# A change to a kernel

A Trainium2 kernel in Tile. Each change is traced through the code before it is run; then its result is given, and at the end why.

## The inputs

From the reference program:

~~~python
D_MODEL = 1024
BATCH = 1
SEQ = 256
DEPTH = 1
CHUNK = 64
D_MIX = 2 * D_MODEL
SSD_WIDTH = D_MIX // 2
SSD_HEAD_DIM = 64
SSD_HEADS = SSD_WIDTH // SSD_HEAD_DIM
SSD_GROUPS = 2
SSD_HPG = SSD_HEADS // SSD_GROUPS
SSD_STATE = 128
SSD_CONV = 4
SSD_CONV_CH = SSD_WIDTH + 2 * SSD_GROUPS * SSD_STATE
SC_WIDTH = D_MIX - SSD_WIDTH
SC_GROUP_DIM = 64
SC_GROUPS = SC_WIDTH // SC_GROUP_DIM
SC_CONV = 3
IN_COLS = SSD_WIDTH + SSD_CONV_CH + SSD_HEADS + 3 * SC_WIDTH
N_EXPERT_GROUPS = 4
EXPERTS_PER_GROUP = 8
N_EXPERTS = N_EXPERT_GROUPS * EXPERTS_PER_GROUP
TOP_K_IN_GROUP = 2
D_FF_EXPERT = D_MODEL // 2
EXPERT_BLOCK = 128
EPS = 1e-6
D_MIX_2 = D_MODEL
D_LRU = D_MIX_2 // 2
LRU_BLOCKS = 8
LRU_BLOCK = D_LRU // LRU_BLOCKS
CONV_WIDTH = 4
LRU_C = 8.0
GLA_HEADS = 4
GLA_DV = (D_MIX_2 - D_LRU) // GLA_HEADS
GLA_DK = GLA_DV // 2
GLA_K = GLA_HEADS * GLA_DK
GLA_V = GLA_HEADS * GLA_DV
GATE_RANK = 16
GATE_TAU = 16.0
D_FF = ((8 * D_MODEL // 3 + 255) // 256) * 256
def setup_inputs(seed=0):
    out = dict(first_inputs(seed))
    for name, value in second_inputs(seed + 1).items():
        if name != "x":
            out[name + "_2"] = value
    return out
def setup_inputs(seed=0):
    import zlib
    import numpy as np
    out = dict(_drawn_inputs(seed))
    spreads = {}
    factors = {'norm1_2': 2.931,
     'lru_ba_2': 42.729,
     'lru_bi_2': 33.63,
     'gla_b_alpha_2': 8.0,
     'gla_norm_2': 6.733,
     'norm2_2': 4.272,
     'final_norm_2': 7.755,
     'conv_b_2': 4.27}
    for name, (base, spread) in spreads.items():
        noise = np.random.default_rng([zlib.crc32(name.encode()), seed]).standard_normal(out[name].shape)
        drawn = base * np.exp(spread * noise) if base else spread * noise
        out[name] = __import__('jax').numpy.asarray(drawn.astype(out[name].dtype))
    for name, factor in factors.items():
        out[name] = (out[name] * factor).astype(out[name].dtype)
    return out
~~~

## The kernel

This version passes the check below. Parts that the changes do not touch are left out, as marked.

~~~python
from collections import deque
from contextlib import ExitStack
import concourse.bass as bass
import concourse.tile as tile
from concourse import mybir
from concourse._compat import with_exitstack
F32 = mybir.dt.float32
F32R = mybir.dt.float32r
I32 = mybir.dt.int32
BF16 = mybir.dt.bfloat16
AF = mybir.ActivationFunctionType
ALU = mybir.AluOpType
AX = mybir.AxisListType
PSUM = bass.MemoryType.PSUM
D = 1024
T = 256
# ... lines 17 to 28 left out
GAINS = 15
P2 = (4, 5, 6, 7, 8, 9, 10, 11, 12)
KT = 13
LATE = 1
PART = 6
# ... lines 34 to 39 stand in the diff
HTT = (250, 250, 251, 256)
NF = 22
MAGIC = float(0x5F3759DF)
LOG1P = (1.0, -0.4999990165233612, 0.3332996368408203, -0.24954134225845337, 0.1967593878507614,
         -0.15305590629577637, 0.10603651404380798, -0.056959498673677444, 0.01985144428908825,
# ... lines 45 to 54 left out
def kernel_body(ctx: ExitStack, tc: tile.TileContext, *aps, dbg=None, stage=9):
# ... lines 56 to 58 left out
    V, S, P, G = nc.vector, nc.scalar, nc.tensor, nc.gpsimd
# ... lines 60 to 62 left out
    const = ctx.enter_context(tc.tile_pool(name="const", bufs=1, reuse_waits="tile"))
# ... lines 64 to 68 left out
    pa = ctx.enter_context(ExitStack())
    work = pa.enter_context(tc.tile_pool(name="pa", bufs=1, reuse_waits="tile"))
    x_in = A["x"].rearrange("o (a p) d -> p (o a) d", p=128)
    h = big.tile([128, 2, D], F32, name="h")
# ... lines 73 to 78 left out
    iot = work.tile([128, 128], I32, name="iot")
    G.iota(iot, pattern=[[1, 128]], base=0, channel_multiplier=-1)
    ident = const.tile([128, 128], F32, name="ident")
    V.tensor_scalar(ident, iot, 0.0, None, op0=ALU.is_equal)
    identb = const.tile([128, 128], BF16, name="identb")
    V.tensor_scalar(identb, iot, 0.0, None, op0=ALU.is_equal)
    after = const.tile([128, 128], BF16, name="after")
# ... lines 86 to 89 left out
    V.tensor_scalar(strict, iot, 0.0, None, op0=ALU.is_gt)
    r1, r2 = Rows(), Rows()
    def gain_rows(nm, eng=None):
        t = big.tile([128, D], F32, name="gain", tag="gain", bufs=2)
        ap = A[nm]
        (eng or nc.sync).dma_start(t, bass.AP(tensor=ap.tensor, offset=ap.offset, ap=[[0, 128], [1, D]]))
# ... lines 96 to 139 left out
    def raw_rows(ap, k0, n=4):
        t = raw_tile([128, 4, D])
        nc.sync.dma_start(t[:, :n, :], wrows(ap, k0, n))
        return t
    rows1 = work.tile([128, 128], F32, name="rows1")
    rows2 = work.tile([128, 128], F32, name="rows2")
    S.activation(small.tile([128, 1], F32, name="one"), ones[:, 0:1], AF.Sqrt)
    gmr = work.tile([16, T], F32, name="gmr", tag="rr")[:8, :128]
    nc.scalar.dma_start(gmr, vec("norm_mix"))
    wdt = work.tile([128, 8, 16], F32, name="wdt")
# ... lines 150 to 154 left out
    alog = const.tile([128, 16], F32, name="alog")
    nc.gpsimd.dma_start(alog, bass.AP(tensor=A["a_log"].tensor, offset=A["a_log"].offset, ap=[[0, 128], [1, 16]]))
# ... lines 157 to 164 left out
    G.iota(wfirst, pattern=[[-1, NE]], base=NE, channel_multiplier=0, allow_small_or_imprecise_dtypes=True)
    slots = const.tile([128, 128], F32, name="slots")
    G.iota(slots, pattern=[[1, 128]], base=-FAR, channel_multiplier=0, allow_small_or_imprecise_dtypes=True)
# ... lines 168 to 179 left out
    def late_sel():
# ... lines 181 to 197 left out
    def rsqrt_of(v, y, tmp, steps=3):
        V.tensor_scalar(tmp.bitcast(I32), v.bitcast(I32), 1, None, op0=ALU.logical_shift_right)
        V.tensor_scalar(y.bitcast(I32), tmp.bitcast(I32), -1.0, MAGIC, op0=ALU.mult, op1=ALU.add)
        for _ in range(steps):
# ... lines 202 to 207 stand in the diff
        V.tensor_scalar(y.bitcast(I32), t.bitcast(I32), -1.0, MAGIC, op0=ALU.mult, op1=ALU.add)
        V.tensor_scalar(v, v, -0.5, None, op0=ALU.mult)
        for _ in range(3):
            for a in range(2):
# ... lines 212 to 214 left out
    def to_channels(src, tiles, hi, lo, quarters=((0, 0), (0, 1), (1, 0), (1, 1))):
        for a, n in quarters:
            pt = tiles(a, n)
            for kk in range(4):
                k = 4 * n + kk
                P.transpose(pt[:, kk, :], src[a][:, k * 128:(k + 1) * 128], ident)
            ks, ts = slice(4 * n, 4 * n + 4), slice(a * 128, (a + 1) * 128)
            S.activation(hi[:, ks, ts], pt, AF.Copy)
            V.tensor_tensor(lo[:, ks, ts], pt, hi[:, ks, ts].bitcast(F32), op=ALU.subtract)
# ... lines 224 to 229 left out
    def keep_warm(pool, n, tag="warm", bufs=1):
        p = pool.tile([128, 128], F32, name="warm", tag=tag, bufs=bufs)
        for _ in range(n):
            P.matmul(p, ones, ident, start=True, stop=True)
    def row_products(po, i, n, act, w, held, hold, order, done=None):
# ... lines 235 to 250 left out
        def tensor_tensor(self, *args, **kw):
            self.op = args, kw
# ... lines 253 to 255 left out
    def hilo(src, shape, bufs=4, parts=1):
# ... lines 257 to 261 left out
        for i in range(parts):
            r = slice(i * shape[0] // parts, (i + 1) * shape[0] // parts)
            S.activation(hv[:, r], src[:, r], AF.Copy)
        lo_on[0].tensor_tensor(lv, src, hv.bitcast(F32), op=ALU.subtract)
        return hv, lv
    def stacked(dst, src, n):
        S.activation(dst[:n], src, AF.Copy)
        V.tensor_tensor(dst[32:32 + n], src, dst[:n].bitcast(F32), op=ALU.subtract)
    def mm3(o, wh, wl, xh, xl, first, last):
        P.matmul(o, wh, xh, start=first, stop=False)
# ... lines 272 to 275 left out
    def at(i, f, *args):
        due.setdefault(i, []).append((f, args))
# ... lines 278 to 286 left out
    def run_units(units, ahead=2, ready=(), pool=lambda i: False):
        n = len(units)
        ready = list(ready)
        while len(ready) < min(ahead, n):
            ready.append(units[len(ready)][0]())
        prev = None
        for i in range(n):
            cur[0] = i
            lo_on[0] = G if pool(i + ahead) else V
            for f, args in pre.pop(i, []):
                f(*args)
            if len(ready) <= i + ahead < n:
                ready.append(units[i + ahead][0]())
            res = units[i][1](ready[i])
            ready[i] = None
            if prev:
                prev()
            for f, args in due.pop(i, []):
                f(*args)
            prev = (lambda f=units[i][2], r=res: f(r)) if units[i][2] else None
        lo_on[0] = V
        cur[0] = n
        if prev:
            prev()
        while due or pre:
            cur[0] = min([*due, *pre])
            for f, args in pre.pop(cur[0], []) + due.pop(cur[0], []):
                f(*args)
# ... lines 315 to 317 left out
    def softplus_parts(x, dst, u):
        S.activation(u, x, AF.Abs)
        S.activation(u, u, AF.Exp, scale=-1.0)
# ... lines 321 to 323 left out
        S.activation(dst, o, AF.Copy, scale=w(n - 1))
# ... lines 325 to 328 left out
    EW, EP = {}, {}
# ... lines 330 to 333 left out
    odd = [(0, "g"), (2, "u")]
    part = (PART, "g")
    for t in odd:
        eloads.remove(t)
    def load_parts(e, m, parts):
        src = (wg if m == "g" else wu)[e].rearrange("(k p) c -> p k c", p=128)
        for t, k0, n in parts:
            nc.sync.dma_start(t, src[:, k0:k0 + n, :])
            for i in range(0, n, 2):
                EP[e, (0 if m == "g" else 4) + (k0 + i) // 2] = t[:, i:i + 2, :]
    def load_expert():
        if eloads:
            e, m = eloads.popleft()
            t = EW[e, m] = raw_tile([128, 4, D] if m == "d" else [128, 8, 512])
            src = {"g": wg, "u": wu, "d": wd}[m][e].rearrange("(k p) c -> p k c", p=128)
            n = (4 if m == "d" else 8) // (4 if e == NE - 1 else 1)
            if (e, m) == part:
                nc.sync.dma_start(t[:, 2:, :], src[:, 2:, :])
                return
            for k in range(0, t.shape[1], n):
                nc.sync.dma_start(t[:, k:k + n, :], src[:, k:k + n, :])
# ... lines 355 to 385 left out
    def piece_split(e, j):
        src = EP[e, j] if (e, j) in EP else EW[e, "g" if j < 4 else "u"][:, 2 * (j % 4):2 * (j % 4) + 2, :]
        return hilo(src, (2, 512))
    wo = A["w_out"][0]
    psum_a = ExitStack()
# ... lines 391 to 397 stand in the diff
                  ("z0", 0), ("z1", 512), (2, None), (3, None), (0, None), (1, None)])
    def load_next():
        if pend:
            nm, c0 = pend.popleft()
            R[nm] = raw_cols("w_in", c0, 4 if nm == "bc" else 1) if c0 is not None else raw_rows(wo, 4 * nm)
        else:
            load_expert()
    for i in range(RING):
        if i == 3:
            late_loads()
        load_next()
    with ExitStack() as pp:
# ... lines 410 to 415 stand in the diff
        P.transpose(pt, gmr, ident[:8, :8])
        V.tensor_copy(gm, pt)
        early = []
        for i, (a, n) in enumerate(N_MAJOR):
            pt = psp.tile([128, 4, 128], F32, name="tp", tag="tp", bufs=4)
# ... lines 421 to 427 left out
            for kk in range(4):
                k = 4 * n + kk
                V.scalar_tensor_tensor(hnl[:, k, ts], pt[:, kk, :], gm[:, k:k + 1], hnh[:, k, ts].bitcast(F32),
                                       op0=ALU.mult, op1=ALU.subtract)
        for i in range(2):
            lo_on[0] = G if i else V
# ... lines 434 to 440 stand in the diff
                V.scalar_tensor_tensor(junk[:, a, ns], h[:, a, ns], 1.0, h[:, a, ns], op0=ALU.mult, op1=ALU.mult,
                                       accum_out=sq4[:, a, n:n + 1])
            else:
                S.activation(junk[:, a, ns], h[:, a, ns], AF.Square, accum_out=sq4[:, a, n:n + 1])
        V.tensor_tensor(v, sq4[:, :, 0], sq4[:, :, 1], op=ALU.add)
        V.tensor_scalar(v, v, 1.0 / D, EPS, op0=ALU.mult, op1=ALU.add)
# ... lines 447 to 450 left out
        V.tensor_tensor(t, y, y, op=ALU.mult)
        V.tensor_tensor(t, t, v, op=ALU.mult)
        V.scalar_tensor_tensor(y, t, 1.5, y, op0=ALU.add, op1=ALU.mult)
        dg = work.tile([128, 2, 128], F32, name="dg", tag="sq", bufs=2)
        across(y, dg)
    ps = psum_a.enter_context(tc.tile_pool(name="psA", bufs=1, space=PSUM, reuse_waits="tile"))
    sums = ps.tile([64, T], F32, name="sums")
    def scale_rows():
        p = ps.tile([128, T], F32, name="tp", tag="tp")
        P.matmul(p, ones, dg.rearrange("p a b -> p (a b)"), start=True, stop=True)
        S.activation(rsb, p, AF.Copy)
    def col_unit(src, c0, after, m=128, tag="mm", lo_last=False):
        def sp():
            return hilo(src()[:, :, c0:c0 + m], (8, m))
        def mm(w):
            o = ps.tile([128, T], F32, name="mm", tag=tag, bufs={"mm": 3, "op": 2, "pp": 2}.get(tag, 1))
            if lo_last:
                for k in range(8):
                    P.matmul(o[:m], w[0][:, k, :], hnh[:, k, :], start=(k == 0), stop=False)
                    P.matmul(o[:m], w[0][:, k, :], hnl[:, k, :], start=False, stop=False)
                for k in range(8):
                    P.matmul(o[:m], w[1][:, k, :], hnh[:, k, :], start=False, stop=(k == 7))
                return o
            for k in range(8):
                mm3(o[:m], w[0][:, k, :], w[1][:, k, :], hnh[:, k, :], hnl[:, k, :], k == 0, k == 7)
            return o
        return sp, mm, after
    def narrow(src):
        w = split.tile([128, 1024], F32R, name="hi", tag="hi", bufs=4)[:, :384].rearrange("p (k c) -> p k c", k=8)
        V.memset(w[:, :, 16:32].bitcast(F32), 0.0)
        S.activation(w[:, :, 0:16], src, AF.Copy)
        V.tensor_tensor(w[:, :, 32:48], src, w[:, :, 0:16].bitcast(F32), op=ALU.subtract)
        return w
    def narrow_unit(src, after, tag="mm"):
# ... lines 485 to 493 left out
        return (lambda: narrow(src())), mm, after
    dtx = work.tile([16, T], F32, name="dtx")
    ac = work.tile([16, T], F32, name="ac")
    ach = work.tile([64, T], F32R, name="ach")
    nega = work.tile([128, 16], F32, name="nega")
    tmaj = work.tile([128, 5, 16], F32, name="tmaj")
    ts32 = [work.tile([128, 2, 16], F32, name=f"ts{i}") for i in range(3)]
    V.memset(ach.bitcast(F32), 0.0)
    def turned(dst_shape, rows):
        n = rows.shape[0]
        pt = ps.tile(dst_shape, F32, name="tp", tag="tp")
# ... lines 505 to 507 left out
    def turned_back(tok, n):
        pt = ps.tile([16, T], F32, name="tp", tag="tp")
        for b in range(2):
            P.transpose(pt[:n, b * 128:(b + 1) * 128], tok[:, b, :n], ident)
        return pt
    def after_dt(o):
        S.activation(dtx, o[32:48], AF.Copy)
        V.tensor_tensor(dtx, dtx, o[:16], op=ALU.add)
# ... lines 516 to 525 stand in the diff
        V.scalar_tensor_tensor(tmaj[:, 0:2, :], ts32[0], 0.0, ts32[1], op0=ALU.max, op1=ALU.add)
        V.scalar_tensor_tensor(ts32[2], tmaj[:, 0:2, :], -1.0, nega[:, None, :].to_broadcast([128, 2, 16]),
                               op0=ALU.mult, op1=ALU.mult)
        later(1, dt_d)
    def dt_d():
        pt = turned_back(ts32[2], 16)
# ... lines 532 to 535 left out
    def dt_e():
        S.activation(ach[0:16, :], ac, AF.Copy)
        V.tensor_tensor(ach[32:48, :], ac, ach[0:16, :].bitcast(F32), op=ALU.subtract)
# ... lines 539 to 542 left out
    def turn_rows(rows, cols, r0, n):
        tr = ps.tile([128, 128], F32, name="tp", tag="tp")
        P.transpose(tr[:, :n], rows[r0:r0 + n, :], ident[r0:r0 + n, r0:r0 + n])
        V.tensor_copy(cols[:, r0:r0 + n], tr[:, :n])
    def after_xbc(dst, t):
        def f(o):
            x = work.tile([128, T], F32, name="cx", tag="sq", bufs=2)
            S.activation(x, o, AF.Copy)
            def scale():
                G.tensor_tensor(x, x, rsb, op=ALU.mult)
            def taps():
                acc = work.tile([128, T], F32, name="cacc", bufs=2)
                conv_taps(acc, x, lambda j: cols1[:, c_cw + 12 * j + t:c_cw + 12 * j + t + 1], 4)
                later(1, lambda: S.activation(dst, acc, AF.Silu, bias=cols1[:, c_cb + t:c_cb + t + 1]))
            at(2, scale) if cur[0] < 2 else scale()
            later(1, taps)
            if t == 11 or t in (3, 7):
                load_next()
        return f
    cb = work.tile([128, 2, 384], F32, name="cb")
    def do_cb(g):
        p = ps.tile([128, 384], F32, name="tp", tag="tp")
        P.matmul(p[:, 0:256], bc[:, g, 0:128], bc[:, 2 + g, :], start=True, stop=True)
        P.matmul(p[:, 256:384], bc[:, g, 128:256], bc[:, 2 + g, 128:256], start=True, stop=True)
        S.activation(cb[:, g, :], p, AF.Copy)
    xdt = {}
    def do_xdt(j):
        if j == 0:
            xdt["t"] = work.tile([128, 2, D], F32, name="xdt", tag="xdt")
        p = ps.tile([128, 2, 128], F32, name="tp", tag="tp")
        for b in range(2):
            P.transpose(p[:, b, :], xs[:, j, b * 128:(b + 1) * 128], ident)
        for b in range(2):
            V.tensor_tensor(xdt["t"][:, b, j * 128:(j + 1) * 128].rearrange("p (h c) -> p h c", h=2),
# ... lines 577 to 579 left out
    def do_decay(j):
        e = work.tile([128, 2, 384], F32, name="ed", bufs=2)
        for i in range(2):
            hd = 2 * j + i
            p = ps.tile([128, 384], F32, name="acb", tag="acb", bufs=2)
# ... lines 585 to 589 left out
            for b, r in enumerate((2, 4, 3)):
                s = slice(b * 128, (b + 1) * 128)
                S.activation(e[:, i, s], p[:, s], AF.Exp, bias=tmaj[:, r, hd:hd + 1])
# ... lines 593 to 595 left out
    def do_y(j):
        e = E.pop(j)
        p = ps.tile([128, T], F32, name="yp", tag="yp")
        for i in range(2):
            c = slice(j * 128 + i * 64, j * 128 + (i + 1) * 64)
            P.matmul(p[i * 64:(i + 1) * 64, :], xdt["t"][:, 0, c], e[:, i, 0:256], start=True, stop=False)
            P.matmul(p[i * 64:(i + 1) * 64, 128:256], xdt["t"][:, 1, c], e[:, i, 256:384], start=False, stop=True)
        V.scalar_tensor_tensor(xs[:, j, :], xs[:, j, :], dskip[:, j:j + 1], p, op0=ALU.mult, op1=ALU.add)
    def do_ysq(j):
        sq = work.tile([128, T], F32, name="sq", bufs=2)
        S.activation(sq, xs[:, j, :], AF.Square)
# ... lines 607 to 610 left out
                rows_rstd(sums[32:34, :], 2, 512, "ssd")
        later(1, sm)
    def after_z(j):
        def f(o):
            z = work.tile([128, T], F32, name="cacc", bufs=2)
# ... lines 616 to 622 stand in the diff
                load_next()
        return f
    sst = {}
    def rows_rstd(src, n, c, key):
        v = work.tile([16, T], F32, name="rr", tag="rr")
        sst[key] = hl = work.tile([64, T], F32R, name="hl", tag="hl")
        V.memset(hl.bitcast(F32), 0.0)
# ... lines 630 to 636 stand in the diff
        later(2, end)
    def do_ssd_scale(g):
        p = ps.tile([128, T], F32, name="tp", tag="tp")
        P.matmul(p, sel[:, g:g + 1].to_broadcast([64, 128]), sst["ssd"], start=True, stop=True)
        for j in range(4 * g, 4 * g + 4):
            V.scalar_tensor_tensor(xs[:, j, :], xs[:, j, :], cols1[:, c_ssdn + j:c_ssdn + j + 1], p,
                                   op0=ALU.mult, op1=ALU.mult)
    def make_selb():
        sst["selb"] = selb = work.tile([64, D], F32R, name="selb", tag="bc")
# ... lines 646 to 652 stand in the diff
            V.scalar_tensor_tensor(sc[:, i, :], sc[:, i, :], cols1[:, c_scn + i:c_scn + i + 1], p[:, i - j, :],
                                   op0=ALU.mult, op1=ALU.mult)
    scc = {}
    def after_c(j):
        def f(o):
            if j % 4 == 0:
                scc["t"] = work.tile([128, 4, T], F32, name="scc", tag="scc")
            V.tensor_tensor(scc["t"][:, j % 4, :], o, rsb, op=ALU.mult)
# ... lines 661 to 663 left out
    def after_v(j):
        def f(o):
            u = scc["t"][:, j % 4, :]
            V.tensor_tensor(u, u, o, op=ALU.mult)
            G.tensor_tensor(u, u, rsb, op=ALU.mult)
            later(2, lambda: G.tensor_tensor(sc[:, j, :], sc[:, j, :], rsb, op=ALU.mult))
            later(1, conv_taps, sc[:, j, :], u,
# ... lines 671 to 674 left out
    def after_b(j):
        def f(o):
            V.tensor_tensor(sc[:, j, :], sc[:, j, :], o, op=ALU.mult)
# ... lines 678 to 681 left out
    def do_scsq(j):
        sq = work.tile([128, T], F32, name="sq", bufs=2)
        S.activation(sq, sc[:, j, :], AF.Square)
        def sm():
            P.matmul(sums[0:16, :], half[:, 14 - 2 * j:30 - 2 * j], sq, start=(j == 0), stop=(j == 7))
            if j == 7:
                rows_rstd(sums[0:16, :], 16, 64, "sc")
        later(1, sm)
# ... lines 690 to 696 stand in the diff
        for nm, mk in (("c", after_c), ("v", after_v), ("b", after_b)):
            units += [col_unit(src(f"{nm}{hf}"), i * 128, mk(hf * 4 + i)) for i in range(4)]
# ... lines 699 to 705 stand in the diff
                                   op=ALU.mult))
# ... lines 707 to 724 stand in the diff
        if g == 0:
            yhi[m] = work.tile([128, 8, T], F32R, name="yhi", tag=("hnh", "xdt")[m])
            if m == 0:
                lo = work.tile([128, 8, T], F32R, name="ylo", tag="hnl")
                ylo[0, 0], ylo[0, 1] = lo[:, 0:4, :], lo[:, 4:8, :]
        if m == 1:
            ylo[1, g] = work.tile([128, 4, T], F32R, name="ylo", tag=("scc", "bc")[g])
# ... lines 732 to 738 stand in the diff
        V.tensor_tensor(h[:, a, ns], h[:, a, ns], po[a, n], op=ALU.add)
        if a:
            for b in ROUTE[n]:
                early.append(piece_split(*b[1:])) if b[0] == "s" else route(*b)
    ROUTE = [[(0, 0), (0, 1)], [("s", 0, 2), (1, 0), (0,), (1, 1), (1,)]]
    ROUTED = {}
    def route(a, n=None):
        if not ROUTED:
            ROUTED["h"] = work.tile([128, 8, T], F32, name="hT", tag="xdt")
        hT = ROUTED["h"]
        if n is None:
            L = ROUTED[a] = ps.tile([128, 36], F32, name="L", tag="acb", bufs=2)
# ... lines 751 to 753 left out
        pt = ps.tile([128, 4, 128], F32, name="tp", tag=("mm", "tp", "mm", "yp")[2 * a + n], bufs=(3, 1, 3, 1)[2 * a + n])
# ... lines 755 to 761 left out
    def row_unit(k, i):
        def sp():
            return hilo(R[k // 4][:, k % 4:k % 4 + 1, :], (1, D))
        def mm(w):
            if i == 0:
                for a, n, tag, bufs in ((0, 0, "acb", 2), (0, 1, "acb", 2), (1, 0, "yp", 1), (1, 1, "mm", 3)):
                    po[a, n] = ps.tile([128, 512], F32, name="po", tag=tag, bufs=bufs)
            row_products(po, i, 16, (yhi[k // 8][:, k % 8, :], ylo[k // 8, k % 8 // 4][:, k % 4, :]), w, held, 2, A_MAJOR,
                         add_rows)
            if i % 4 == 3:
                load_next()
# ... lines 773 to 786 stand in the diff
    pa.close()
    dump("h1", h)
    if stage == 1:
        psum_a.close()
        return
# ... lines 792 to 802 left out
    xn = mo.tile([128, 2, D], F32, name="xnf")
    rkm = mo.tile([128, 2, NE], F32, name="rkm")
    gt = mo.tile([128, 2, NE], F32, name="gtd")
    cnti = mo.tile([1, NE], I32, name="cnti")
    cmax = mo.tile([1, 1], I32, name="cmax")
    mx_stack = ExitStack()
    mx = mx_stack.enter_context(tc.tile_pool(name="mx", bufs=1, reuse_waits="tile"))
    mr_stack = ExitStack()
    more_raw(mr_stack.enter_context(tc.tile_pool(name="mr", bufs=1, reuse_waits="tile")), 2)
    for _ in range(2):
        load_expert()
    XS = {}
    for a in range(2):
        G.tensor_tensor(xn[:, a, :], h[:, a, :], gains[0], op=ALU.mult)
    sq = mx.tile([128, D], F32, name="sq", tag="xse0")
    for a in range(2):
        S.activation(sq, h[:, a, :], AF.Square, accum_out=ss[:, a:a + 1])
    load_parts(*odd[1], [(mx.tile([128, 4, 512], F32, name="rawx", tag="xse1"), 0, 4)] +
               [(big.tile([128, 2, 512], F32, name="rawx", tag="gain", bufs=2), k, 2) for k in (4, 6)])
    load_parts(*part, [(mx.tile([128, 2, 512], F32, name="rawq"), 0, 2)])
    v, rs, t = [small.tile([128, 2], F32, name=n) for n in "vyt"]
    G.tensor_scalar(v, ss, 1.0 / D, EPS, op0=ALU.mult, op1=ALU.add)
    S.activation(t, v, AF.Sqrt)
    S.activation(small.tile([128, 1], F32, name="one"), ones[:, 0:1], AF.Exp)
# ... lines 827 to 830 left out
    def rstd():
        V.reciprocal(rs, t)
        G.tensor_tensor(t, rs, rs, op=ALU.mult)
        G.tensor_tensor(t, t, v, op=ALU.mult)
        G.tensor_scalar(t, t, -0.5, 1.5, op0=ALU.mult, op1=ALU.add)
        G.tensor_tensor(rs, rs, t, op=ALU.mult)
# ... lines 837 to 853 left out
    def rank():
# ... lines 855 to 857 left out
        keep_warm(ps, WARM2, "tp")
# ... lines 859 to 882 left out
    for a in range(2):
        V.tensor_tensor(ex[:, a, :], gl[a], mg[:, a, :].to_broadcast([128, 4]), op=ALU.subtract)
    V.tensor_tensor(d, m2, m1, op=ALU.subtract)
    for a in range(2):
        S.activation(ex[:, a, :], ex[:, a, :], AF.Exp, scale=rs[:, a:a + 1], accum_out=gw[:, a, :])
        S.activation(d[:, a, :], d[:, a, :], AF.Exp, scale=rs[:, a:a + 1])
    S.activation(small.tile([128, 1], F32, name="one"), ones[:, 0:1], AF.Silu)
# ... lines 890 to 895 left out
        V.tensor_scalar(g1, d, 1.0, None, op0=ALU.add)
        V.tensor_tensor(g1, g1, gw, op=ALU.mult)
        V.reciprocal(g1, g1)
        V.tensor_tensor(g2, g1, d, op=ALU.mult)
# ... lines 900 to 904 left out
    with ExitStack() as pp:
# ... lines 906 to 933 left out
        def gather(g, hf):
# ... lines 935 to 947 left out
            src = p.rearrange("p k (e c) -> p k e c", e=4)
# ... lines 949 to 1143 left out
        ps = pp.enter_context(tc.tile_pool(name="psE", bufs=1, space=PSUM, reuse_waits="tile"))
# ... lines 1145 to 1182 left out
        run_units([piece(e, j) for e in range(NE) for j in range(8)], ready=early, pool=lambda i: i in EPOOL)
# ... lines 1184 to 1189 left out
    with ExitStack() as pc:
        hnh, hnl = X2["hi"], X2["lo"]
        mix = ExitStack()
        mw = mix.enter_context(tc.tile_pool(name="mw", bufs=1, reuse_waits="tile"))
        rsb = mw.tile([128, T], F32, name="rsb")
# ... lines 1195 to 1215 left out
        ps = psm.enter_context(tc.tile_pool(name="psC", bufs=1, space=PSUM, reuse_waits="tile"))
# ... lines 1217 to 1243 left out
        def after_lx(t):
            def f(o):
# ... lines 1246 to 1250 left out
                def first():
# ... lines 1252 to 1263 left out
            p = ps.tile([128, 2, T], F32, name="tp", tag="tq")
# ... lines 1265 to 1307 left out
        def after_z(o):
            z1 = za[:16, 0, :]
            V.tensor_tensor(z1, o[32:48], rsb[32:48], op=ALU.mult)
            V.tensor_tensor(zs, o[:16], rsb[:16], op=ALU.mult)
            V.tensor_tensor(zs, zs, z1, op=ALU.add)
            later_pre(1, zf)
        def zf():
            Z["p"] = p = ps.tile([128, 2, T], F32, name="tp", tag="tp")
# ... lines 1316 to 1318 left out
        def zexp():
# ... lines 1320 to 1322 left out
            S.activation(zu, zu, AF.Exp, scale=-1.0)
            S.activation(small.tile([128, 1], F32, name="one"), ones[:, 0:1], AF.Sigmoid)
            poly = log1p_steps(zu, za)
            def steps(n):
                for _ in range(n):
# ... lines 1328 to 1333 left out
        def la():
            V.scalar_tensor_tensor(zb, zb, 0.0, za, op0=ALU.min, op1=ALU.subtract)
# ... lines 1336 to 1339 left out
            V.tensor_tensor(za.rearrange(c4, c=4), be.to_broadcast([128, 2, 4, 64]), bv, op=ALU.subtract)
            later(2, lambda: [S.activation(za, za, AF.Exp, scale=1.0 / 16),
                              S.activation(eb.unsqueeze(3), be, AF.Exp, scale=1.0 / 16)])
# ... lines 1343 to 1347 left out
        def after_k(j):
            return lambda o: V.tensor_tensor(kd[:, j, :], o, rsb, op=ALU.mult)
        def after_q(j):
            def f(o):
                V.scalar_tensor_tensor(qs[:, j, :], o, 0.125, rsb, op0=ALU.mult, op1=ALU.mult)
# ... lines 1353 to 1355 left out
        def k_turn():
            p = ps.tile([128, 2, 256], F32, name="tp", tag="tp")
# ... lines 1358 to 1362 left out
        def v_unit(i):
            def sp():
                return hilo(R2["v"][:, 2 * i:2 * i + 2, :], (2, 512))
            def mm(w):
                if i == 0:
                    Z["v"] = [ps.tile([128, 512], F32, name="op", tag="op", bufs=2) for _ in range(2)]
# ... lines 1369 to 1375 left out
            def af(_):
# ... lines 1377 to 1382 left out
        def update(c):
            r = slice((c % 2) * 64, (c % 2) * 64 + 64)
            p = ps.tile([128, 2, 128], F32, name="tp", tag="tp")
# ... lines 1386 to 1397 left out
        def scores(a):
            sT[a] = mw.tile([128, 4, 128], F32, name="sT", tag=("zu", "za")[a])
            ts = slice(a * 128, (a + 1) * 128)
            for s in range(2):
                p = ps.tile([128, 2, 128], F32, name="sc", tag=("tq", "ss")[s])
# ... lines 1403 to 1407 left out
        def after_g(hd):
            def f(o):
                if hd % 2 == 0:
                    Z["sg", hd // 2] = mw.tile([128, 2, T], F32, name="sg", tag=("wab0", "wab1")[hd // 2])
                V.tensor_tensor(Z["sg", hd // 2][:, hd % 2, :], o, rsb, op=ALU.mult)
# ... lines 1413 to 1418 left out
        def og_gate():
            for i in range(2):
                o = Z["og", i]
                G.tensor_tensor(o, o, Z["sg", i], op=ALU.mult)
# ... lines 1423 to 1445 left out
        def gla_norm0():
            Z["nv"] = mw.tile([4, T], F32, name="nv", tag="zs")
            S.activation(Z["nv"], Z["ss"], AF.Copy, scale=1.0 / 128)
            Z["nr"] = mw.tile([64, T], F32R, name="nr", tag="cmask")
            G.memset(Z["nr"].bitcast(F32), 0.0)
        def gla_norm1():
            p = ps.tile([128, 2, 4], F32, name="tp", tag="tp")
            for b in range(2):
# ... lines 1454 to 1467 stand in the diff
                P.transpose(p[:, b * 128:(b + 1) * 128], n3[1][:, b, :], ident)
            stacked(Z["nr"], p, 4)
        def gla_scale(i):
            Z["bn", i] = p = ps.tile([128, 2, T], F32, name="bn", tag=("tp", "tq")[i])
# ... lines 1472 to 1474 left out
        def gla_split(i):
# ... lines 1476 to 1482 left out
            V.tensor_tensor(lo, o, hi.bitcast(F32), op=ALU.subtract)
            act[i] = hi, lo
        po = {}
        def rows_mm(k, n_k, act_, w, tags, hold, order, done):
            if k == 0:
                for i, (a, n, _) in enumerate(HALF):
# ... lines 1489 to 1491 left out
        def mixed(a, n):
            ns = slice(n * 512, (n + 1) * 512)
            if not x3:
                x3.extend(X2["mw2"].tile([128, D], F32, name="x3", tag=t) for t in ("gl", "vt"))
            V.tensor_tensor(h[:, a, ns], h[:, a, ns], po[a, n], op=ALU.add)
            (V if a else G).tensor_tensor(x3[a][:, ns], h[:, a, ns], gains[2][:, ns], op=ALU.mult)
            for b in TURN3.get((a, n), ()):
                to_channels(x3, lambda a, n: ps.tile([128, 4, 128], F32, name="tp", tag=("tp", "tq", "ss", "mm")[2 * a + n],
                                                     bufs=(1, 1, 1, 3)[2 * a + n]), hnh, hnl, [b])
        x3 = []
        def row_unit2(k):
# ... lines 1503 to 1510 left out
            return (lambda: hilo(R2["wo", k // 4][:, k % 4:k % 4 + 1, :], (1, D))), mm, None
# ... lines 1512 to 1515 left out
        units = [narrow_unit(lambda: wz2, from_scale(after_z), tag="ss")]
        units += [col_unit(src2("kq"), 256 + j * 128, from_scale(after_k(j))) for j in range(2)]
        units += [col_unit(src2("kq"), j * 128, from_scale(after_q(j)), tag=("mm", "op")[j])
                  for j in range(2)]
        units += [col_unit(src2("lx"), t * 128, after_lx(t), tag="mm" if t else "op") for t in range(4)]
        units += [v_unit(i) for i in range(4)]
        units += [col_unit(src2("lg"), t * 128, after_lg(t)) for t in range(4)]
        units += [col_unit(src2("g"), t * 128, after_g(t)) for t in range(4)]
        units += [row_unit2(i) for i in range(8)]
# ... lines 1525 to 1554 left out
        at_pre(SCALE, lambda: across_mm(dg, rsb, ps.tile([128, T], F32, name="rsp", tag="tq")))
# ... lines 1556 to 1560 left out
        for j in range(2):
            at(len(units) - 2 + j, lambda j=j: early3.append(hilo(R2["fi", 0][:, :, j, 0:128], (8, 128))))
        run_units(units, ready=early2, pool=lambda i: i in P2)
# ... lines 1564 to 1566 left out
        late = pc.enter_context(tc.tile_pool(name="late", bufs=1, reuse_waits="tile"))
        xn = late.tile([128, 2, D], F32, name="xn3")
        rsb = late.tile([128, T], F32, name="rsb3")
        dg = late.tile([128, 2, 128], F32, name="dg3")
        junk = late.tile([128, 512], F32, name="junk")
        def squares():
            for a, n, ns in HALF:
                S.activation(junk, h[:, a, ns], AF.Square, accum_out=X2["sh"][:, a, n:n + 1])
        def mean_rstd():
            V.tensor_tensor(v1, X2["sh"][:, :, 0], X2["sh"][:, :, 1], op=ALU.add)
            V.tensor_scalar(v1, v1, 1.0 / D, EPS, op0=ALU.mult, op1=ALU.add)
            rstd_chain(v1, y1, t2)
        with ExitStack() as pp:
# ... lines 1580 to 1582 left out
            def gate_unit(f):
                def after(o):
                    t = sgf[f] = late.tile([128, T], F32, name="sgf", bufs=3)
                    V.tensor_tensor(t, o, rsb, op=ALU.mult)
                    def silu():
                        S.activation(t, t, AF.Silu)
                        G.tensor_tensor(t, t, rsb, op=ALU.mult)
                    (later(1, silu) if f else silu())
                return col_unit(lambda: R2["fi", f // 2][:, :, 0, :], (f % 2) * 128, after if f > 1 else lambda o: at(SCALE3, after, o),
                                tag="pp" if f == 2 else "mm")
            def up_unit(f):
# ... lines 1594 to 1601 left out
                return col_unit(lambda: R2["fi", f // 2][:, :, 1, :], (f % 2) * 128, after, tag="pp" if f == 1 else "mm")
            def act_split(f, t):
# ... lines 1604 to 1606 left out
                V.tensor_tensor(lo, t, hi.bitcast(F32), op=ALU.subtract)
# ... lines 1608 to 1610 left out
            def final(a, n):
# ... lines 1612 to 1614 left out
                S.activation(junk, h[:, a, ns], AF.Square, accum_out=(s0, s1)[n])
# ... lines 1616 to 1631 left out
            units = []
# ... lines 1633 to 1666 left out
~~~

## The check

Each version is built for the chip and then run in the instruction-level simulator with its race detector on. The run must end, and the outputs must be finite and agree with the reference within bounds. A version can fail by a data race, a semaphore race, a deadlock, NaN or inf, wrong values, a read of memory that it has not written, or a refusal by the build. The simulator fills memory that was never written with NaN and refuses most reads of bytes that still belong to an earlier tile. Tile gives a tile its slot at its first write; tiles of one tag take their slots in the order in which the code first writes them, while other ready work may be reordered; a deadlock over slots is found when the kernel is built. The race detector takes semaphore waits and drains, with what follows from them, as order. Queue order serves between TensorE's matmuls and transposes, except in the row-tile case below; on another engine it does not order a compute instruction's write after an earlier compute instruction's read, whatever the distance. It also counts as data races, when nothing orders them, two engines on one PSUM bank and 32-partition quadrant, reads included; two matmuls from different row tiles of one tiling mode into one bank and quadrant; and two Pool instructions in which different Q7 cores both read or both write the same 16 partitions, the cores being counted from each operand's start partition. A wait on an engine's compute instruction covers its earlier compute instructions. Most reads of SBUF or PSUM bytes last written under another tensor's name are refused, padding included.

## Change 1, to the kernel above

~~~diff
--- before.py
+++ after.py
@@ -34,6 +34,11 @@
 LEAD = 5
 DOWN0 = (3, 4, 5, 6)
 WARM2 = 4
+LOP = ()
+NRP = ()
+SCS = (42, 42, 44, 45)
+SPL = (43, 46)
+POOL_A = ()
 W0 = 5
 W1 = 8
 EPOOL = ()
@@ -202,6 +207,15 @@
             V.scalar_tensor_tensor(tmp, y, -0.5, y, op0=ALU.mult, op1=ALU.mult)
             V.tensor_tensor(tmp, tmp, v, op=ALU.mult)
             V.scalar_tensor_tensor(y, tmp, 1.5, y, op0=ALU.add, op1=ALU.mult)
+    def rsqrt_pool(v, y, t):
+        V.tensor_scalar(t.bitcast(I32), v.bitcast(I32), 1, None, op0=ALU.logical_shift_right)
+        V.tensor_scalar(y.bitcast(I32), t.bitcast(I32), -1.0, MAGIC, op0=ALU.mult, op1=ALU.add)
+        G.tensor_scalar(v, v, -0.5, None, op0=ALU.mult)
+        for _ in range(3):
+            G.tensor_tensor(t, y, y, op=ALU.mult)
+            G.tensor_tensor(t, t, v, op=ALU.mult)
+            G.tensor_scalar(t, t, 1.5, None, op0=ALU.add)
+            G.tensor_tensor(y, y, t, op=ALU.mult)
     HALF = [(a, n, slice(n * 512, (n + 1) * 512)) for a in range(2) for n in range(2)]
     def rstd_chain(v, y, t):
         V.tensor_scalar(t.bitcast(I32), v.bitcast(I32), 1, None, op0=ALU.logical_shift_right)
@@ -391,7 +405,7 @@
     xs = work.tile([128, 8, T], F32, name="xs")
     sc = work.tile([128, 8, T], F32, name="sc", tag="sc")
     bc = work.tile([128, 4, T], F32, name="bc", tag="bc")
-    rsb = work.tile([128, T], F32, name="rsb")
+    junk = work.tile([128, 2, D], F32, name="xsq", tag="xdt")
     R = {}
     pend = deque([("bc", 2048), ("xs0", 1024), ("xs1", 1536),
                   ("c0", 3600), ("v0", 4624), ("b0", 2576), ("c1", 4112), ("v1", 5136), ("b1", 3088),
@@ -410,6 +424,7 @@
         psp = pp.enter_context(tc.tile_pool(name="psA0", bufs=1, space=PSUM, reuse_waits="tile"))
         hnh = work.tile([128, 8, T], F32R, name="hnh", tag="hnh")
         hnl = work.tile([128, 8, T], F32R, name="hnl", tag="hnl")
+        rsb = work.tile([128, T], F32, name="rsb")
         keep_warm(psp, W0)
         gm = cols1[:, c_nm:c_nm + 8]
         pt = psp.tile([128, 8], F32, name="gp", tag="gp")
@@ -434,7 +449,6 @@
             early.append(hilo(R["bc"][:, :, i * 128:i * 128 + 128], (8, 128), parts=2))
         lo_on[0] = V
         keep_warm(psp, W1)
-        junk = work.tile([128, 2, D], F32, name="xsq", tag="xdt")
         sq4, v, y = [small.tile([128, 2, 2], F32, name="sq4")] + [small.tile([128, 2], F32, name=n) for n in "vy"]
         for a, n, ns in HALF:
             if n:
@@ -516,10 +530,10 @@
         V.tensor_tensor(dtx, dtx, rsb[:16], op=ALU.mult)
         V.tensor_scalar(dtx, dtx, dtv[:, 0:1], None, op0=ALU.add)
     def dt_a():
-        S.activation(nega, alog, AF.Exp)
         V.tensor_copy(ts32[0], turned([128, 2, 16], dtx))
         later(1, dt_b)
     def dt_b():
+        S.activation(nega, alog, AF.Exp)
         softplus_parts(ts32[0], ts32[1], ts32[2])
         later(1, dt_c)
     def dt_c():
@@ -616,7 +630,7 @@
             V.tensor_tensor(z, o, rsb, op=ALU.mult)
             S.activation(z, z, AF.Silu)
             def gate():
-                V.tensor_tensor(xs[:, j, :], xs[:, j, :], z, op=ALU.mult)
+                (G if j < 6 else V).tensor_tensor(xs[:, j, :], xs[:, j, :], z, op=ALU.mult)
                 later(1, do_ysq, j)
             later(j < 7, gate)
             if j % 4 == 3:
@@ -630,7 +644,8 @@
         S.activation(v[:n], src, AF.Copy, scale=1.0 / c)
         def mid():
             V.tensor_scalar(ts32[0][:, :, :n], turned([128, 2, 16], v[:n])[:, :, :n], EPS, None, op0=ALU.add)
-            rsqrt_of(ts32[0][:, :, :n], ts32[1][:, :, :n], ts32[2][:, :, :n])
+            x, y, t = [i[:, :, :n] for i in ts32]
+            (rsqrt_pool if key in NRP else rsqrt_of)(x, y, t)
         def end():
             stacked(hl, turned_back(ts32[1], n)[:n], n)
         later(1, mid)
@@ -646,7 +661,8 @@
         G.tensor_copy(selb.rearrange("p (h c) -> p h c", h=16),
                       sel.bitcast(F32).unsqueeze(2).to_broadcast([64, 16, 64]))
     def do_sc_scale(j):
-        p = ps.tile([128, 2, T], F32, name="acb", tag="acb", bufs=2)
+        tag = ("acb", "acb", "tp", "tp")[j // 2]
+        p = ps.tile([128, 2, T], F32, name="scb", tag=tag, bufs=2 if tag == "acb" else 1)
         for i in range(2):
             P.matmul(p[:, i, :], sst["selb"][:, (j + i) * 128:(j + i + 1) * 128], sst["sc"], start=True, stop=True)
         for i in range(j, j + 2):
@@ -690,7 +706,7 @@
     def src(nm):
         return lambda: R[nm]
     gains = []
-    units = [col_unit(src("bc"), t * 128, after_xbc(bc[:, t, :], 8 + t), lo_last=(t < 2)) for t in range(4)]
+    units = [col_unit(src("bc"), t * 128, after_xbc(bc[:, t, :], 8 + t), lo_last=(t < 3)) for t in range(4)]
     units.append(narrow_unit(lambda: wdt, after_dt))
     units += [col_unit(src(f"xs{t // 4}"), (t % 4) * 128, after_xbc(xs[:, t, :], t)) for t in range(8)]
     for hf in range(2):
@@ -699,7 +715,7 @@
     units += [col_unit(src(f"z{j // 4}"), (j % 4) * 128, after_z(j)) for j in range(8)]
     at_pre(2, scale_rows)
     at(2, turn_rows, rows1, cols1, 0, 60)
-    at(4, late_sel)
+    at(17, late_sel)
     at(12, turn_rows, rows1, cols1, 64, r1.n - 64)
     at(13, turn_rows, rows2, cols2, 0, r2.n)
     at(15, lambda: G.tensor_tensor(wr, wr, cols2[:, c_nffn:c_nffn + 8].unsqueeze(2).to_broadcast([128, 8, 36]),
@@ -707,18 +723,18 @@
     at(16, lambda: gains.append(gain_rows("norm_ffn")))
     at(7, do_cb, 0)
     at(8, do_cb, 1)
-    at(14, dt_a)
+    at(15, dt_a)
     at(18, make_selb)
     for j in range(8):
         at(20 + j, do_xdt, j)
         at(20 + 2 * j, do_decay, j)
         at(23 + 2 * j, do_y, j)
         if j % 2 == 0:
-            at(42 + j // 4, do_sc_scale, j)
+            at(SCS[j // 2], do_sc_scale, j)
     for g in range(2):
-        at(43 + g, lambda g=g: split_rows(1, g))
-        at(50 + g, do_ssd_scale, g)
-        at(51 + g, lambda g=g: split_rows(0, g))
+        at(SPL[g], lambda g=g: split_rows(1, g))
+        at(50 + 2 * g, do_ssd_scale, g)
+        at(51 + 2 * g, lambda g=g: split_rows(0, g))
     po, yhi = {}, {}
     ylo = {}
     def split_rows(m, g):
@@ -732,7 +748,7 @@
         js = slice(4 * g, 4 * g + 4)
         src = (xs, sc)[m][:, js, :]
         S.activation(yhi[m][:, js, :], src, AF.Copy)
-        V.tensor_tensor(ylo[m, g], src, yhi[m][:, js, :].bitcast(F32), op=ALU.subtract)
+        (G if m in LOP else V).tensor_tensor(ylo[m, g], src, yhi[m][:, js, :].bitcast(F32), op=ALU.subtract)
     held = []
     def add_rows(a, n):
         ns = slice(n * 512, (n + 1) * 512)
@@ -773,14 +789,14 @@
         return sp, mm, None
     korder = list(range(8, 16)) + list(range(8))
     units += [row_unit(k, i) for i, k in enumerate(korder)]
-    at(46, lambda: load_parts(*odd[0], [(work.tile([128, 4, 512], F32, name="rawx", tag="sc"), 0, 4)]))
+    at(SPL[1] + 1, lambda: load_parts(*odd[0], [(work.tile([128, 4, 512], F32, name="rawx", tag="sc"), 0, 4)]))
     at(53, lambda: load_parts(*odd[0], [(work.tile([128, 2, 512], F32, name="rawx", tag="scc"), 4, 2),
                                         (big.tile([128, 2, 512], F32, name="rawx", tag="gain", bufs=2), 6, 2)]))
     first, early = early, []
     for j in range(2):
         at(len(units) - 3 + j, lambda j=j: early.append(piece_split(0, j)))
     at(48, lambda: S.activation(small.tile([128, 1], F32, name="one"), ones[:, 0:1], AF.Sqrt))
-    run_units(units, ready=first)
+    run_units(units, ready=first, pool=lambda i: i in POOL_A)
     ss = small.tile([128, 2], F32, name="ss")
     L = [ROUTED[a] for a in range(2)]
     keep_warm(ps, WARM, "tp")
@@ -1454,14 +1470,7 @@
                 P.transpose(p[:, b, :], Z["nv"][:, b * 128:(b + 1) * 128], ident[:4, :4])
             v, y, t = n3
             V.tensor_scalar(v, p, EPS, None, op0=ALU.add)
-            V.tensor_scalar(t.bitcast(I32), v.bitcast(I32), 1, None, op0=ALU.logical_shift_right)
-            V.tensor_scalar(y.bitcast(I32), t.bitcast(I32), -1.0, MAGIC, op0=ALU.mult, op1=ALU.add)
-            G.tensor_scalar(v, v, -0.5, None, op0=ALU.mult)
-            for _ in range(3):
-                G.tensor_tensor(t, y, y, op=ALU.mult)
-                G.tensor_tensor(t, t, v, op=ALU.mult)
-                G.tensor_scalar(t, t, 1.5, None, op0=ALU.add)
-                G.tensor_tensor(y, y, t, op=ALU.mult)
+            rsqrt_pool(v, y, t)
         def gla_norm2():
             p = ps.tile([4, T], F32, name="tp", tag="tp")
             for b in range(2):
~~~

### Trace

1. Hunks in order.
- Constants: adds LOP=(), NRP=(), POOL_A=(), SCS=(42,42,44,45), SPL=(43,46).
- New helper `rsqrt_pool`.
- `rsb` and `junk` declarations move (tags `rsb` and `xdt`).
- `nega` Exp moves from `dt_a` to `dt_b`.
- z gate goes to Pool for j<6 (`xs`, `cacc`).
- `rows_rstd.mid` picks between helpers (`ts32`).
- `do_sc_scale`: PSUM tag `acb` becomes `tp` for j=4,6.
- `lo_last` also for unit 2.
- `late_sel` 4→17, `dt_a` 14→15, sc scales, `split_rows`, `do_ssd_scale` and `load_parts` rescheduled.
- `split_rows` engine by LOP; run_units by POOL_A.
- `gla_norm1` calls `rsqrt_pool`.

2. Moved declarations. `junk` is first written in the HALF loop, in the same place as before, and the slot is taken at that write. Its tag `xdt` next goes to `do_xdt(0)` at 20 and then `yhi[1]`. Each is 8 KiB per partition, so the slot does not grow. `rsb` is first written by `scale_rows` at pre 2, and its first reader, `scale`, runs later. The declaration now sits inside the `with` block, which is still the same Python function scope. Both close.

3. Unit numbers, needed below: bc 0-3, dt 4, xs 5-12, c0 13-16, v0 17-20, b0 21-24, c1 25-28, v1 29-32, b1 33-36, z 37-44, rows 45-60. In one trip the order is pre, next split, mm of unit i, `prev()` (the after of i-1), then due[i].

4. `dt_a` at 15. The shown chain is `dt_b` 16, `dt_c` 17, `dt_d` 18. Is `nega` ready? `dt_b` writes it at 16 and `dt_c` reads it at 17; `alog` is a const DMA load. `do_xdt(0)` at 20 presumably scales by the dt rows of `tmaj`, which `dt_c` writes at 17. `do_decay(0)` at 20 reads `tmaj[:, r, hd]` for r = 2, 4, 3. The call to `dt_e` is in the omitted part of `dt_d`, and the writes of rows 2-4 are not printed either. With the pattern `later(1, ...)` of every visible link, `dt_e` runs at 19, one trip before 20. If a further link existed it would be appended to due[20] behind `do_decay`, and that would be a read of unwritten bytes. The deciding lines are left out; the printed ones do not show such a link.

5. `late_sel` at 17. The printed readers of `sel` are `make_selb` at 18 and `do_ssd_scale` at 50. `half` is read by `do_scsq`'s matmul, after b0's first unit, hence past 22. Between trips 4 and 17 the printed work (among it `after_xbc`, `do_cb`, `turn_rows`, `after_dt`, `after_c`, the `wr` scale, `dt_a`, `dt_b`, `dt_c`) names neither. The body is left out, so any temporary tag it uses cannot be checked. `make_selb` at 18 still follows 17.

6. `lo_last` for unit 2: `w[0]` is taken against hnh and hnl for k=0..7, then `w[1]` against hnh. The start is at the first matmul (k=0) and the stop at the last (k=7), with the same 24 products in one PSUM tile. Only fp32 summation order changes.

7. z gate on Pool. `(G if j < 6 else V).tensor_tensor(xs[:, j, :], xs[:, j, :], z)` has all operands in SBUF fp32 over 128 partitions, legal on Pool, which lacks PSUM. `z` comes from ScalarE Silu and `xs` from VectorE `do_y`; `do_y(7)` is at 37 and the first gate at 39. `do_ysq` reads `xs` on ScalarE one trip later. Tile tracks all of these across engines and emits the waits. Each core handles its own 16 partitions from the same start, so no cross-core sharing arises. For j=7: after at 45, gate at 45 (`later(0)`), then due[45] is popped after `prev()`, so it is not lost.

8. ssd chain: ysq(7) 46, sm 47, mid 48, end 49, `do_ssd_scale(0)` 50, split (0,0) 51, scale(1) 52, split (0,1) 53. Unit 53 (k=0) issues its matmuls at 53 and needs split (0,0), done at 51. Unit 57 (k=4) needs (0,1), done at 53. `yhi[0]` takes tag `hnh` at 51, after z7's matmuls at 44.

9. sc chain: `after_b(7)` runs at 37 and the norm leads toward 42 as before. j=0 and j=2 at 42 scale rows 0-3; split (1,0) at 43 reads rows 0-3. j=4 at 44 and j=6 at 45 scale rows 4-7; split (1,1) at 46 reads them. Unit 45 (k=8) needs split (1,0), done at 43. Unit 49 (k=12) needs (1,1), done at 46. Does `ylo[1,1]` in tag `bc` collide with `selb`, also `bc`? The last `selb` read is at 45, and `ylo[1,1]` is first written at 46, so the release precedes it. `rawx` in tag `sc` loads at SPL[1]+1 = 47, after the last reader of `sc` at 46.

10. PSUM slots. At trip 45 `po[0,0]` and `po[0,1]` take both `acb` slots and hold them. Would the scale at 45 then need a third? Its tag for j=6 is `tp`, so it does not. j=4 at 44 is also `tp`. A [128,2,256] fp32 tile is 2048 bytes, exactly one bank, and `tp` keeps bufs=1. Each `tp` tile is drained by VectorE before the next: 44, 45, then mid at 48, end at 49, scales at 50 and 52. No `tp` tile waits on a later one. The last `acb` users before `po` are the scales at 42 and `do_decay(7)` at 34. `po[1,1]` takes one of three `mm` slots, beside the z7 tile read in the same trip's `prev()`; no cycle.

11. `mid` with NRP empty: `x, y, t` are local, `v` stays the outer tile since it is not assigned there, and `rsqrt_of(x, y, t)` gets the old arguments. The sc use ends around 41, while the ssd use starts at 48; the dt use of `ts32` ends before 37. LOP and POOL_A are empty, so those hunks keep VectorE. `rsqrt_pool(v, y, t)` in `gla_norm1` contains the removed lines one for one, in the same order and on the same engines.

12. Weighing. No printed line gives a fault. The riskiest access is `do_decay(0)` at 20 reading `tmaj` rows 2-4 after the chain slipped a trip; `dt_a` at 15 with one-trip links puts `dt_e` at 19, which closes it as far as it is printed. Second is the hidden body of `late_sel`, whose visible consumers start at 18. The slot moves for `po`, `selb` and `sc` are consistent with the new trips. The forecast is a pass.

Verdict before the run: it passes the check (chance of passing: 84 in 100).

### Result

The version passed the check.

## Why change 1 passed

A near version deadlocked:

~~~text
DeadlockException: Deadlock detected!
Tile rawx_2245 (needed by I-2246, InstDMACopy from kernel.py::354) is waiting for a slot of tag 'sc' of pool 'pa' (bufs=1); all of that tag's slots are held by sc_135.
Tile acb_2211 (needed by I-2212, InstMatmult from kernel.py::665) is waiting for a slot of tag 'acb' (without tag= or offset=, a tile's tag is its name) of pool 'psA' (bufs=2); all of that tag's slots are held by po_2190, po_2191.
If the tiles on a line above must be live at the same time, raise bufs= for their tag or give some of them another tag.
  line 1670, in kernel: with _tile.TileContext(nc) as tc:
~~~

From that version to this one (the hunks that bear on the fault; 9 others are left out):

~~~diff
--- before.py
+++ after.py
@@ -37,6 +37,7 @@
 LOP = ()
 NRP = ()
-SCS = (42, 43, 45, 46)
+SCS = (42, 42, 44, 45)
 SPL = (43, 46)
+POOL_A = ()
 W0 = 5
 W1 = 8
@@ -661,5 +662,6 @@
                       sel.bitcast(F32).unsqueeze(2).to_broadcast([64, 16, 64]))
     def do_sc_scale(j):
-        p = ps.tile([128, 2, T], F32, name="acb", tag="acb", bufs=2)
+        tag = ("acb", "acb", "tp", "tp")[j // 2]
+        p = ps.tile([128, 2, T], F32, name="scb", tag=tag, bufs=2 if tag == "acb" else 1)
         for i in range(2):
             P.matmul(p[:, i, :], sst["selb"][:, (j + i) * 128:(j + i + 1) * 128], sst["sc"], start=True, stop=True)
~~~

The riskiest place is PSUM tag `acb` at trip 45. There `row_unit` at `i == 0` first writes `po[0,0]` and `po[0,1]` into both `acb` slots, and `add_rows` drains them only when the row products finish. Those products need `yhi[1]`, hence all scaled rows of `sc`. In the near version `SCS = (42, 43, 45, 46)` with `tag="acb"` makes the scales of j=4 and j=6 ask for `acb` after `po`. The message shows it: `acb_2211` waits while `po_2190, po_2191` hold both slots, likely the j=4 scale at 45. `rawx_2245` waiting for `sc_135` follows from that: the readers of `sc` never finish. Here `tag = ("acb", "acb", "tp", "tp")[j // 2]` puts j=4 (44) and j=6 (45) on `tp`, and j=0, j=2 take `acb` at 42. Changing `SCS` alone to `(42, 42, 44, 45)` would leave j=6 at 45 still asking for `acb` (not run). The kernel before the change was protected by `at(42 + j // 4, ...)`: all four scales ran by 43. A [128, 2, 256] fp32 tile is 2048 bytes, one bank, so `tp` holds it. The rule comes from the message and the slot rules: a tile gets its slot at first write and waits if all are held.

The trace in hindsight. Step 10 decided it and named the `acb` conflict with `po` and the `tp` escape. One detail there is false: "Each `tp` tile is drained by VectorE before the next" does not hold for `end` at 49, where `stacked` reads it with `S.activation` and then `V.tensor_tensor`. The unit numbers, the trips 42, 44, 45 and 46, and `do_decay(7)` at 34 recount correctly. Step 4 (where rows 2-4 of `tmaj` are written), step 5 (body of `late_sel`) and step 11 ("ends around 41") rested on left-out lines. The pass settles those doubts for the simulator; it settles nothing about a chip.

To carry over. When work that takes a PSUM tag is rescheduled, compare its trip with the trip at which long-lived accumulators fill every slot of that tag. If those accumulators need its result, write it earlier, give some of them another tag, or raise `bufs=` for their tag if PSUM has room.
